# A change to a kernel

A Trainium2 kernel in raw Bass. Each change is traced through the code before it is run; then its result is given, and at the end why.

## The inputs

From the reference program:

~~~python
D_MODEL = 1024
BATCH = 1
SEQ = 256
DEPTH = 1
N_HEADS = 8
HEAD_DIM = 64
ATTN_WIDTH = N_HEADS * HEAD_DIM
ROPE_THETA = 10000.0
MOBA_BLOCK = 256
MOBA_TOPK = 3
Q_CHUNK = 64
SSM_GROUP_SIZE = 16
SSM_GROUPS = 32
SSM_WIDTH = SSM_GROUPS * SSM_GROUP_SIZE
SSM_STATE = 64
DT_MIN = 0.001
DT_MAX = 0.1
IN_WIDTH = SSM_WIDTH + 3 * ATTN_WIDTH + 2 * D_MODEL
N_EXPERTS = 32
TOP_K = 4
D_FF = D_MODEL
SWIGLU_ALPHA = 1.702
SWIGLU_LIMIT = 7.0
MOE_BLOCK = 128
NORM_EPS = 1e-6
NEG_INF = -1e30
DEPTH_2 = 2
NEG_INF_2 = -1e30
TINY = 1e-30
D_FF_2 = 2816
Q_BLOCK = 128
MLA_HEADS = 8
MLA_NOPE = 64
MLA_ROPE = 32
MLA_V = 64
MLA_Q_LORA = 256
MLA_KV_LORA = 128
GLA_HEADS = 4
GLA_DK = 64
GLA_DV = 128
GLA_GATE_RANK = 16
GLA_GATE_TAU = 16.0
GLA_CHUNK = 64
NSA_HEADS = 16
NSA_KV_GROUPS = 4
NSA_HEAD_DIM = 64
NSA_CMP_LEN = 32
NSA_CMP_STRIDE = 16
NSA_CMP_HIDDEN = 128
NSA_SEL_LEN = 64
NSA_TOP_N = 16
NSA_WINDOW = 512
NSA_Q_BLOCK = 64
NSA_FORCE_SCORE = 1e4
HY_IN = sum(HY_SPLITS)
def setup_inputs(seed=0):
    out = dict(first_inputs(seed))
    for name, value in second_inputs(seed + 1).items():
        if name != "x":
            out[name + "_2"] = value
    return out
def setup_inputs(seed=0):
    import zlib
    import numpy as np
    out = dict(_drawn_inputs(seed))
    spreads = {}
    factors = {'ffn_post_g': 3.179,
     'ssm_lam_re': 200.0,
     'b_gate': 8.0,
     'b_up': 8.0,
     'b_down': 8.0,
     'ffn_norm_2': 3.745,
     'mix_norm_2': 3.271,
     'mla_q_norm_2': 8.0,
     'mla_kv_norm_2': 8.0,
     'gla_b_a_2': 3.35,
     'gla_out_norm_2': 7.688,
     'nsa_pos_k_2': 21.42,
     'final_norm_2': 22.846,
     'nsa_pos_v_2': 23.142,
     'ssm_c_re': 4.657}
    for name, (base, spread) in spreads.items():
        noise = np.random.default_rng([zlib.crc32(name.encode()), seed]).standard_normal(out[name].shape)
        drawn = base * np.exp(spread * noise) if base else spread * noise
        out[name] = jnp.asarray(drawn.astype(out[name].dtype))
    for name, factor in factors.items():
        out[name] = (out[name] * factor).astype(out[name].dtype)
    return out
~~~

## The kernel

This version passes the check below. Parts that the changes do not touch are left out, as marked.

~~~python
from contextlib import ExitStack
import numpy as np
import concourse.bass as bass
from concourse import mybir
F32 = mybir.dt.float32
I32 = mybir.dt.int32
ALU = mybir.AluOpType
ACT = mybir.ActivationFunctionType
AX_X = mybir.AxisListType.X
P = 128
S = 256
TT = S // P
D = 1024
KT = D // P
# ... lines 15 to 17 left out
E = 32
TOP_K = 4
DFF = 1024
DFF2 = 2816
STEP_COLS = 256
STEP_TILES = STEP_COLS // P
# ... lines 24 to 29 stand in the diff
SSM_G, SSM_C, SSM_N = 32, 16, 64
SSM_W = SSM_G * SSM_C
SSM_TILES = SSM_G * SSM_N // P
SSM_Q = 4
HEADS, HD = 8, 64
# ... lines 35 to 37 left out
GLA_H, GLA_DK, GLA_DV, GLA_RANK, GLA_TAU, CHUNK = 4, 64, 128, 16, 16.0, 64
NCH = S // CHUNK
NSA_H, NSA_G = 16, 4
CMP_LEN, CMP_STRIDE, CMP_HID = 32, 16, 128
N_CMP = (S - CMP_LEN) // CMP_STRIDE + 1
SLOT = STEP_WIDTH
# ... lines 44 to 50 left out
TURN = 6.283185
PARAMS = [("c", KT), ("lam_re", SSM_TILES), ("lam_im", SSM_TILES), ("log_dt", SSM_TILES), ("d_skip", SSM_W // P),
# ... lines 53 to 59 stand in the diff
          ("e", 4, "inv_freq_64", 32)]
def offsets(table):
    at, out = 0, {}
# ... lines 63 to 66 left out
PARAM_AT, PARAM_W = offsets(PARAMS)
CONST_AT, CONST_W = offsets(CONSTS)
ANGLE_AT, ANGLE_W = offsets([(n, w) for n, _, _, w in ANGLES])
ADA_COLS = 768
ADA_UNITS = 16
ADA_N = ADA_COLS // 2
HYA = Q_LORA + KV_LORA + MLA_ROPE + GLA_RANK
SIGNALS = """small_loaded rows_loaded step_dve step_act step_pool phase_end
 cond_sig cond_ready ada_ready ada_act ada_dve
 sumsq meansq root xn_ready xT_ready hT_act hT_dve x_ready
 proj_ready proj_act proj_dve rope_dve rope_pool
 ssm_prep_act ssm_prep_dve trig_arg trig_done table_free bu_ready bu_read rotated ssm_y_ready ssm_y_read gelu_in gelu_done glu_ready glu_sig ys_ready
# ... lines 79 to 86 stand in the diff
 out_ready out_read final_loaded stored arena_free""".split()
class Steps:
    def __init__(self, engine, sem):
        self.engine, self.sem, self.n = engine, sem, 0
    def mark(self, instruction):
        instruction.then_inc(self.sem, 1)
        self.n += 1
        return instruction
    def wait(self):
        self.engine.wait_ge(self.sem, self.n)
class Item:
    def __init__(self, src, width, slot, free, landed):
        self.src, self.width, self.slot, self.free, self.landed = src, width, slot, free, landed
class Unit:
    def __init__(self, kind, first, last, at, dv, gate=None, q=None, k=None, v=None, p=None, out=None):
        self.kind, self.first, self.last, self.at, self.dv, self.gate = kind, first, last, at, dv, gate
# ... lines 103 to 110 stand in the diff
        nonlocal turn
        slot = turn % 3
        turn += 1
        landed[slot] += 16
        plan[name] = Item(src, width, slot, freed[slot], landed[slot])
        order.append(plan[name])
        freed[slot] = done
# ... lines 118 to 124 left out
    for j in range(4):
        item(f"merge{j}", ("merge", j), SLOT, (sig["merge_ready"], 2 * j + 2))
# ... lines 127 to 140 stand in the diff
    for j in range(4):
        item(f"hy{j}", ("hy_in", j), HYA * KT if j == 0 else 4096, (sig["proj_ready"], 8 + 2 * j + 2))
# ... lines 143 to 148 left out
        item(f"nsa{j}", ("nsa_in", j), 4096, (sig["proj_ready"], 16 + 2 * j + 2))
    item("nsa_c", ("nsa_c", 0), 4096 + 384 + 128, (sig["cmp_kv"], 2))
# ... lines 151 to 157 stand in the diff
def con(k, name, a=None, b=None):
    lo, hi = CONST_AT[name]
    return k["consts"][:, lo + (a or 0):(lo + b if b is not None else hi)]
# ... lines 161 to 164 left out
def end_phase(k, eng, n):
    eng.drain().then_inc(k["sig"]["phase_end"], 1)
    eng.wait_ge(k["sig"]["phase_end"], 4 * n)
def ada_scalar(k, act):
    s = k["sig"]
    act.wait_ge(s["small_loaded"], 64)
    act.activation(k["cond"][:, 0:KT], par(k, "c"), ACT.Sigmoid).then_inc(s["cond_sig"], 1)
    for u in range(0, ADA_UNITS, 2):
        act.wait_ge(s["ada_ready"], u + 1)
        act.activation(k["rows"][:, u * ADA_N:(u + 1) * ADA_N], k["ps"][u % 4][:, 0:ADA_N], ACT.Copy).then_inc(s["ada_act"], 1)
def ada_vector(k, dve):
# ... lines 176 to 178 left out
    k["vs"].mark(dve.tensor_tensor(k["cond"][:, KT:2 * KT], k["cond"][:, 0:KT], par(k, "c"), ALU.mult))
    k["vs"].mark(dve.memset(k["one_row"][:, :], 1.0))
# ... lines 181 to 188 stand in the diff
    dve.wait_ge(s["ada_dve"], 8)
# ... lines 190 to 195 left out
            k["vs"].mark(dve.scalar_tensor_tensor(out=r, in0=r, scalar=1.0, in1=g, op0=ALU.add, op1=ALU.mult))
        else:
            k["vs"].mark(dve.tensor_tensor(r, r, g, ALU.mult))
    k["vs"].wait()
    dve.drain().then_inc(s["x_ready"], 1)
def ada_tensor(k, pe):
# ... lines 202 to 204 left out
    for u in range(ADA_UNITS):
        j, half = divmod(u, 2)
        it = k["plan"][f"ada{j}"]
        if half == 0:
            pe.wait_ge(k["landed"][it.slot], it.landed)
        if u >= 4:
            pe.wait_ge(s["ada_act"] if u % 2 == 0 else s["ada_dve"], (u - 4) // 2 + 1)
        bank = k["ps"][u % 4][:, 0:ADA_N]
        pe.matmul(bank, k["one_row"][0:1, :], k["ada_b"][0:1, u * ADA_N:(u + 1) * ADA_N], start=True, stop=False)
        for kt in range(KT):
            at = kt * ADA_COLS + half * ADA_N
# ... lines 216 to 219 left out
    vs = k["vs"]
# ... lines 221 to 224 left out
        lo, hi = ANGLE_AT[name]
# ... lines 226 to 236 left out
        vs.mark(dve.scalar_tensor_tensor(out=ang, in0=turns, scalar=-part, in1=ang, op0=ALU.mult, op1=ALU.add))
# ... lines 238 to 252 left out
def norm_scalar(k, act, i, gain):
# ... lines 254 to 259 left out
    for b in range(2):
        act.wait_ge(s["xT_ready"], 4 * i + b + 1)
        for kk in range(2):
            kt = 2 * b + kk
            src = k["ps"][b][:, kk * S:(kk + 1) * S]
            if gain is None:
                ins = act.activation(k["hT"][:, kt, :], src, ACT.Copy)
            else:
                ins = act.activation(k["hT"][:, kt, :], src, ACT.Copy, scale=gain[:, kt:kt + 1])
# ... lines 269 to 271 left out
    vs = k["vs"]
# ... lines 273 to 280 left out
            dve.tensor_scalar(k["xn"][:, t, :], k["x"][:, t, :], r, None, ALU.mult).then_inc(s["xn_ready"], 1)
        else:
            g, sh = rows
            vs.mark(dve.scalar_tensor_tensor(out=k["xn"][:, t, :], in0=k["x"][:, t, :], scalar=r, in1=g, op0=ALU.mult, op1=ALU.mult))
            vs.wait()
            dve.tensor_tensor(k["xn"][:, t, :], k["xn"][:, t, :], sh, ALU.add).then_inc(s["xn_ready"], 1)
# ... lines 287 to 289 left out
            ins = dve.tensor_copy(k["hT"][:, 2 * b:2 * b + 2, :].rearrange("p a b -> p (a b)"), k["ps"][b][:, :])
# ... lines 291 to 293 left out
                ins = dve.tensor_scalar(k["hT"][:, kt, :], k["ps"][b][:, kk * S:(kk + 1) * S], gain[:, kt:kt + 1], None, ALU.mult)
# ... lines 295 to 326 left out
        bank = k["ps"][u % 4][:, 0:d.shape[1]]
# ... lines 328 to 336 left out
        for ff in range(2):
# ... lines 338 to 346 left out
    lo, hi = src[:, :, 0:half], src[:, :, half:2 * half]
# ... lines 348 to 356 left out
    lo, hi = ANGLE_AT[name]
    return table[0:p, lo:hi]
def ssm_prep_vector(k, dve):
    s, vs, w = k["sig"], k["vs"], k["ssm_small"]
# ... lines 361 to 431 left out
    time = spread(con(k, "time"), SSM_Q)
# ... lines 433 to 437 left out
        lo = spread_last(k["ssm_small"][:, 7 * n + q * SSM_Q:7 * n + (q + 1) * SSM_Q], S)
# ... lines 439 to 466 left out
    s, vs = k["sig"], k["vs"]
# ... lines 468 to 503 left out
    lo = PARAM_AT["d_skip"][0]
# ... lines 505 to 539 left out
        for ff in range(2):
# ... lines 541 to 562 left out
        k["vs"].mark(dve.tensor_tensor(y, y, k["ssm_sig"][:, b, :], ALU.mult))
# ... lines 564 to 570 left out
        for src, n, col in pieces:
# ... lines 572 to 581 left out
        src = k["ps"][b % 4][0:n, 0:cols]
# ... lines 583 to 610 left out
        bank = k["ps"][u.full % 2]
# ... lines 612 to 616 left out
        bank = k["ps"][2 + u.all % 2]
# ... lines 618 to 648 left out
    s, vs = k["sig"], k["vs"]
# ... lines 650 to 686 left out
        for t, (lo, hi) in enumerate(((0, P), (P, 3 * P))):
# ... lines 688 to 707 left out
        lo = HD * (h % 2)
# ... lines 709 to 718 left out
        lo = MLA_V * (h % 2)
# ... lines 720 to 729 left out
        lo, g = HD * (h % 2), h // (NSA_H // NSA_G)
# ... lines 731 to 743 left out
def merge_tensor(k, pe):
    s = k["sig"]
    pe.wait_ge(s["o_copied"], HEADS)
    for m in range(4):
# ... lines 748 to 750 left out
        for ff in range(2):
# ... lines 752 to 754 left out
            gate, branch = k["ps"][2 * (u % 2)], k["ps"][2 * (u % 2) + 1]
            for g in range(2):
                for kt in range(KT):
                    at = (g * KT + kt) * 256 + ff * P
                    pe.matmul(gate[:, g * S:(g + 1) * S], w[:, at:at + P], k["hT"][:, kt, :], start=kt == 0, stop=kt == KT - 1)
                for kt in range(4):
                    at = 4096 + (g * 4 + kt) * 256 + ff * P
# ... lines 762 to 772 left out
    s, vs = k["sig"], k["vs"]
# ... lines 774 to 776 left out
        vs.mark(dve.tensor_tensor(m, m, k["ps"][2 * (u % 2) + 1][:, :], ALU.mult))
        vs.wait()
        dve.tensor_tensor(k["catT"][:, u, :], m[:, 0:S], m[:, S:2 * S], ALU.add).then_inc(s["merged"], 1)
def out_tensor(k, pe, names, base, src):
    s = k["sig"]
    for half, name in enumerate(names):
        it = k["plan"][name]
        pe.wait_ge(k["landed"][it.slot], it.landed)
        for t in range(TT):
            bank = k["ps"][4 + 2 * half + t]
# ... lines 787 to 789 left out
def post_norm_scalar(k, act, sem, sem_at, src, done, base):
    s = k["sig"]
    for u in range(4):
        if sem is not None:
            act.wait_ge(sem, sem_at[u])
        half, t = divmod(u, 2)
# ... lines 796 to 799 left out
def post_norm_vector(k, dve, src, done, base, row):
    s, vs = k["sig"], k["vs"]
# ... lines 802 to 804 left out
    dve.tensor_scalar(k["ss"][:, 2:4], k["ss"][:, 0:2], 1.0 / D, EPS, ALU.mult, ALU.add).then_inc(s["post_mean"], 1)
    dve.wait_ge(s["post_root"], base + 1)
    vs.mark(dve.reciprocal(k["ss"][:, 4:6], k["ss"][:, 2:4]))
    vs.wait()
    for u in range(4):
        half, t = divmod(u, 2)
        g = k["rows"][:, row * D + half * 512:row * D + (half + 1) * 512]
        x = k["x"][:, t, half * 512:(half + 1) * 512]
        vs.mark(dve.scalar_tensor_tensor(out=k["fold"][:, :], in0=src(half, t), scalar=k["ss"][:, 4 + t:5 + t], in1=g, op0=ALU.mult, op1=ALU.mult))
# ... lines 814 to 816 left out
    dve.drain().then_inc(s["x_ready"], 1)
def router_tensor(k, pe):
    s = k["sig"]
    lo = PARAM_AT["router_w"][0]
    for t in range(TT):
# ... lines 822 to 827 stand in the diff
    mm.then_inc(s["weights_T"], 1)
    pe.wait_ge(s["weights_T_done"], 1)
    pe.wait_ge(s["tie_loaded"], 32)
    for half in range(2):
        for t in range(TT):
            mm = pe.matmul(k["ps"][2 * half + t][:, :], k["wT"][0:E, t * P:(t + 1) * P], k["b_down"][0:E, half * 512:(half + 1) * 512], start=True, stop=True)
    mm.then_inc(s["y_init"], 1)
def router_vector(k, dve):
    s, vs = k["sig"], k["vs"]
    dve.wait_ge(s["router_ready"], 1)
    lg = k["logits"]
    for t in range(TT):
        vs.mark(dve.tensor_tensor(lg[:, t, :], k["ps"][4][:, t * E:(t + 1) * E], par(k, "router_b"), ALU.add))
# ... lines 841 to 844 left out
    dve.tensor_scalar(k["stat"][:, 0, 2:4], k["stat"][:, 0, 0:2], -1.0, None, ALU.mult).then_inc(s["router_in"], 1)
    dve.wait_ge(s["tie_loaded"], 32)
    for t in range(TT):
        mine, other = spread_last(lg[:, t, :], E), spread(lg[:, t, :], E)
        vs.mark(dve.tensor_tensor(k["rank_eq"][:, :, :], other, mine, ALU.is_equal))
        vs.mark(dve.tensor_tensor(k["rank_gt"][:, :, :], other, mine, ALU.is_gt))
        vs.wait()
        vs.mark(dve.tensor_tensor(k["rank_eq"][:, :, :], k["rank_eq"][:, :, :], k["tie"][:, :, :], ALU.mult))
        vs.wait()
        vs.mark(dve.tensor_tensor(k["rank_gt"][:, :, :], k["rank_gt"][:, :, :], k["rank_eq"][:, :, :], ALU.add))
# ... lines 855 to 860 stand in the diff
    vs.wait()
# ... lines 862 to 866 left out
    for t in range(TT):
# ... lines 868 to 879 stand in the diff
    for t in range(TT):
        act.activation(k["wexp"][:, t, :], k["logits"][:, t, :], ACT.Exp, bias=k["stat"][:, 0, 2 + t:3 + t]).then_inc(s["router_exp"], 1)
def gate_up(k, pe, n, slot, parity, landed):
    s = k["sig"]
    w = k["ring"][slot]
    pe.wait_ge(k["landed"][slot], landed)
    pe.wait_ge(s["gu_drained"], n + 1)
    for g in range(2):
        bank = k["ps"][2 * parity + g]
        for ff in range(STEP_TILES):
            for kt in range(KT):
                at = g * STEP_GATE + kt * STEP_COLS + ff * P
                mm = pe.matmul(bank[:, ff * S:(ff + 1) * S], w[:, at:at + P], k["hT"][:, kt, :], start=kt == 0, stop=kt == KT - 1)
    mm.then_inc(s["gu_ready"], 1)
def down(k, pe, n, slot, parity, first, last):
    s = k["sig"]
    w = k["ring"][slot]
    pe.wait_ge(s["act_ready"], n + 2)
    for ff in range(STEP_TILES):
        for t in range(TT):
            for half in range(2):
                at = 2 * STEP_GATE + ff * D + half * 512
# ... lines 902 to 983 stand in the diff
    gu(0)
    for m in range(FFN_STEPS):
        if m + 1 < FFN_STEPS:
            gu(m + 1)
# ... lines 988 to 1000 stand in the diff
        dve.drain().then_inc(s["gu_drained"], 1)
    dve.wait_ge(s["down_done"], 2 + base + FFN_STEPS)
    for u in range(4):
        half, t = divmod(u, 2)
        x = k["x"][:, t, half * 512:(half + 1) * 512]
        vs.mark(dve.scalar_tensor_tensor(out=x, in0=k["ps"][4 + u][:, :], scalar=0.5, in1=x, op0=ALU.mult, op1=ALU.add))
    vs.wait()
# ... lines 1008 to 1014 stand in the diff
        if m >= 1:
            act.wait_ge(s["act_ready"], n + 1)
        act.activation(k["sg"][:, :], k["ps"][2 * (n % 2)][:, :], ACT.Sigmoid).then_inc(s["sig_ready"], 1)
def add_out_vector(k, dve, base):
    s, vs = k["sig"], k["vs"]
    for u in range(4):
        half, t = divmod(u, 2)
        dve.wait_ge(s["out_ready"], base + u + 1)
        x = k["x"][:, t, half * 512:(half + 1) * 512]
        vs.mark(dve.tensor_tensor(x, x, k["ps"][4 + u][:, :], ALU.add))
    vs.wait()
    dve.drain().then_inc(s["x_ready"], 1)
# ... lines 1027 to 1032 left out
        for c, (lo, w) in enumerate(((0, Q_LORA), (Q_LORA, KV_LORA))):
# ... lines 1034 to 1038 left out
    s, vs = k["sig"], k["vs"]
# ... lines 1040 to 1046 left out
        for c, (lo, w) in enumerate(((0, Q_LORA), (Q_LORA, KV_LORA))):
# ... lines 1048 to 1053 left out
    lo = PARAM_AT["q_norm"][0]
# ... lines 1055 to 1060 left out
def lora_tensor(k, pe):
# ... lines 1062 to 1065 left out
    for t in range(TT):
        for i in range(4):
# ... lines 1068 to 1074 left out
            else:
                at = 2 * 768 + (i - 2) * 512
# ... lines 1077 to 1113 left out
    at = (2 * t + h // 2) * P
# ... lines 1115 to 1119 left out
        mm = pe.matmul(k["ps"][6][:, c * S:(c + 1) * S], k["params"][0:GLA_RANK, wa + c * P:wa + (c + 1) * P], k["gaT"][0:GLA_RANK, :], start=True, stop=True)
# ... lines 1121 to 1127 left out
        lo = 64 * hh
# ... lines 1129 to 1157 left out
    s, vs = k["sig"], k["vs"]
# ... lines 1159 to 1162 left out
        vs.mark(dve.tensor_scalar(z[:, c, :], k["ps"][6][:, c * S:(c + 1) * S], k["params"][:, ba + c:ba + c + 1], None, ALU.add))
# ... lines 1164 to 1179 left out
        last = b[:, :, CHUNK - 1:CHUNK].to_broadcast([P, NCH, CHUNK])
# ... lines 1181 to 1259 left out
def cmp_tensor(k, pe):
# ... lines 1261 to 1265 left out
        for kt in range(KT):
# ... lines 1267 to 1270 left out
        lo = 64 * c
# ... lines 1272 to 1283 left out
        mm = pe.transpose(k["ps"][4][:, g * N_CMP:(g + 1) * N_CMP], k["kcmp"][0:N_CMP, g, :, :].rearrange("p a b -> p (a b)"), con(k, "ident")[0:N_CMP, 0:N_CMP])
# ... lines 1285 to 1287 left out
    for odd in range(2):
        for n in range(NSA_H):
            t, h = n // 8, n % 8 * 2 + odd
            lo, g = HD * odd, h // (NSA_H // NSA_G)
            at = n * N_CMP
# ... lines 1293 to 1295 left out
    s, vs = k["sig"], k["vs"]
# ... lines 1297 to 1317 left out
    add, one = con(k, "cmp_add"), con(k, "cmp_one")
# ... lines 1319 to 1345 left out
def cmp_scalar(k, act):
    s = k["sig"]
    act.wait_ge(s["gate_in"], 1)
    act.activation(k["gates"][:, :, :].rearrange("p a b -> p (a b)"), k["ps"][6][:, 0:96], ACT.Sigmoid).then_inc(s["gate_sig"], 1)
    for c in range(2):
        act.wait_ge(s["cmp_h"], c + 1)
        act.activation(k["hidT"][:, c, :], k["ps"][4 + c][:, 0:NSA_G * N_CMP], ACT.Sigmoid).then_inc(s["cmp_sig"], 1)
# ... lines 1353 to 1355 left out
def program(nc, src, out):
    ctx = ExitStack()
    with ctx:
        def sem(name):
# ... lines 1360 to 1367 stand in the diff
            k[name] = t
            return t
        ring = [place(ctx, f"slot{i}", [P, SLOT]) for i in range(3)]
# ... lines 1371 to 1375 left out
        work = place(ctx, "work", [P, 2560])
# ... lines 1377 to 1427 left out
        first = dict(k)
        moe = ExitStack()
# ... lines 1430 to 1432 left out
        place(moe, "rank_eq", [P, E, E])
        place(moe, "rank_gt", [P, E, E])
# ... lines 1435 to 1444 stand in the diff
            target[name] = stack.enter_context(nc.sbuf_tensor(f"{name}_{'h' if target is second else 'n'}", shape, F32))
# ... lines 1446 to 1476 left out
        last = ExitStack()
# ... lines 1478 to 1482 left out
        lo = PARAM_AT["ffn_g"][0]
        for q in range(4):
            gain["ffn", q] = k["params"][:, lo + q * KT:lo + (q + 1) * KT]
        lo = PARAM_AT["mix_g"][0]
# ... lines 1487 to 1489 left out
        qk_jobs = [[(k["xn"][:, t, (2 * b + c) * P:(2 * b + c + 1) * P], P, (2 * c + t) * P) for c in range(2) for t in range(TT)] for b in range(4)]
# ... lines 1491 to 1497 stand in the diff
                for it in items:
                    if it.free is not None:
                        sp.wait_ge(*it.free)
# ... lines 1501 to 1507 stand in the diff
            sp.wait_ge(k["sig"]["stored"], 16)
        @block.scalar
        def _(act):
# ... lines 1511 to 1513 left out
            act.dma_start(k["params"][:, :], src["params"]).then_inc(s["small_loaded"], 16)
            act.dma_start(k["consts"][:, :], src["consts"]).then_inc(s["small_loaded"], 16)
            act.dma_start(k["posi"][:, :], src["pos"]).then_inc(s["small_loaded"], 16)
# ... lines 1517 to 1522 stand in the diff
            norm_scalar(f, act, 0, None)
            end_phase(k, act, 1)
            act.wait_ge(s["proj_ready"], 1)
            act.activation(f["uT"][:, 0:2, :].rearrange("p a b -> p (a b)"), k["ps"][0][:, :], ACT.Copy).then_inc(s["proj_act"], 1)
# ... lines 1527 to 1534 left out
            act.dma_start(f["tie"][:, :, :], src["tie"]).then_inc(s["tie_loaded"], 16)
# ... lines 1536 to 1543 stand in the diff
            ffn_scalar(k, act, 0)
# ... lines 1545 to 1575 left out
        def _(dve):
            s = k["sig"]
            for each in (k, f, second, third):
                each["vs"] = Steps(dve, s["step_dve"]) if each is k else k["vs"]
# ... lines 1580 to 1582 left out
            dve.drain().then_inc(s["ssm_prep_dve"], 1)
# ... lines 1584 to 1591 left out
            dve.drain().then_inc(s["rope_dve"], 1)
# ... lines 1593 to 1599 left out
            end_phase(k, dve, 3)
# ... lines 1601 to 1607 stand in the diff
            ffn_vector(k, dve, 0)
# ... lines 1609 to 1638 left out
            dve.tensor_scalar(k["ss"][:, 2:4], k["ss"][:, 0:2], 1.0 / D, EPS, ALU.mult, ALU.add).then_inc(s["meansq"], 1)
# ... lines 1640 to 1643 left out
            for t in range(TT):
                dve.scalar_tensor_tensor(out=k["xn"][:, t, :], in0=k["x"][:, t, :], scalar=k["ss"][:, 4 + t:5 + t], in1=k["final_row"][:, :], op0=ALU.mult, op1=ALU.mult)\
                   .then_inc(s["xn_ready"], 1)
# ... lines 1647 to 1653 stand in the diff
            u_tensor(f, pe)
            project_tensor(f, pe, ["w_qkv0", "w_qkv1", "w_qkv2"], 2, [512] * 3, k["hT"], KT, 0)
# ... lines 1656 to 1664 left out
            out_tensor(f, pe, ["w_out0", "w_out1"], 0, f["catT"])
# ... lines 1666 to 1672 stand in the diff
            norm_tensor(k, pe, 3)
            project_tensor(second, pe, [f"hy{j}" for j in range(4)], 8, [HYA, 512, 512, 512], k["hT"], KT, 8)
# ... lines 1675 to 1699 left out
            project_tensor(third, pe, [f"nsa{j}" for j in range(5)], 16, [512] * 5, k["hT"], KT, 16)
# ... lines 1701 to 1755 left out
def column_items(w, cols):
    return np.stack([flat(by_tile(w[:, a:a + cols])) for a in range(0, w.shape[1], cols)])
def constants():
# ... lines 1759 to 1764 stand in the diff
    c["inv_freq_32"] = np.broadcast_to(np.power(np.float32(10000.0), -np.arange(16, dtype=np.float32) / np.float32(16)), (P, 16))
    c["time"] = np.broadcast_to(np.arange(S, dtype=np.float32), (P, S))
# ... lines 1767 to 1774 left out
    tie = np.broadcast_to((e[None, :] < e[:, None]).astype(np.float32), (P, E, E))
    return np.ascontiguousarray(packed), np.ascontiguousarray(tie)
def layout(a):
# ... lines 1778 to 1793 left out
    b_gu = np.stack([w["b_gate"].reshape(E, KT, P), w["b_up"].reshape(E, KT, P)], axis=2)
    params = {
# ... lines 1796 to 1821 left out
    arr["moe"] = np.concatenate([ffn_steps(w["w_gate"][e], w["w_up"][e], w["w_down"][e]) for e in range(E)])
# ... lines 1823 to 1843 left out
def kernel(**inputs):
# ... lines 1845 to 1848 left out
    src = {n: nc.dram_tensor(f"in_{n}", v.shape, mybir.dt.from_np(v.dtype), kind="ExternalInput").ap() for n, v in arrays.items()}
# ... lines 1850 to 1853 left out
~~~

## The check

Each version is built for the chip and then run in the instruction-level simulator with its race detector on. The run must end, and the outputs must be finite and agree with the reference within bounds. A version can fail by a data race, a semaphore race, a deadlock, NaN or inf, wrong values, a read of memory that it has not written, or a refusal by the build. The simulator fills memory that was never written with NaN and refuses most reads of bytes that still belong to an earlier tile.

## Change 1, to the kernel above

~~~diff
--- before.py
+++ after.py
@@ -24,6 +24,7 @@
 STEP_GATE = KT * STEP_COLS
 STEP_WIDTH = 2 * STEP_GATE + STEP_TILES * D
 MOE_STEPS = DFF // STEP_COLS
+MOE_SLOTS = P
 FFN_STEPS = DFF2 // STEP_COLS
 ALPHA = 1.702
 LIMIT = 7.0
@@ -53,7 +54,7 @@
           ("router_b", E), ("ffn_g", 4 * KT), ("mix_g", 2 * KT), ("q_norm", Q_LORA // P), ("kv_norm", 1),
           ("b_a", 2), ("out_norm", GLA_DV), ("w_a2", GLA_H * GLA_DK), ("pos_kv", CMP_LEN),
           ("ct_re", SSM_TILES * 32), ("ct_im", SSM_TILES * 32), ("router_w", KT * E), ("b_gu", E * 16)]
-CONSTS = [("ident", P), ("causal", 3 * P), ("inv_freq_64", 32), ("inv_freq_32", 16), ("time", S),
+CONSTS = [("ident", P), ("causal", 3 * P), ("before", P), ("inv_freq_64", 32), ("inv_freq_32", 16), ("time", S),
           ("gla_mask", P), ("gla_keep", S), ("cmp_add", TT * N_CMP), ("cmp_one", TT * N_CMP)]
 ANGLES = [("a0", 0, "inv_freq_64", 32), ("a1", 1, "inv_freq_64", 32), ("b0", 2, "inv_freq_64", 32),
           ("b1", 3, "inv_freq_64", 32), ("m0", 2, "inv_freq_32", 16), ("m1", 3, "inv_freq_32", 16),
@@ -79,8 +80,9 @@
  heads_T heads_T_act heads_T_dve score_ready masked negmax exp_done p_norm pT_ready pT_copied o_ready o_copied
  merge_ready merge_sig merged
  mix_square moe_square post_mean post_root
- router_ready router_exp router_in weights_ready weights_T weights_T_done y_init tie_loaded
- gu_ready gu_drained gate_ready sig_ready swi_step act_ready down_done y_drained
+ router_ready router_exp router_in weights_ready weights_T weights_T_done y_init y_kept tie_loaded chosen places_ready flag_ready
+ moe_ones moe_weighed moe_xe moe_xe_read moe_wT moe_wT_read moe_gu moe_gu_read moe_gate moe_sig moe_step moe_act moe_down moe_y_read moe_share moe_added moe_tensor_done moe_done
+ gu_ready gu_drained sig_ready swi_step act_ready down_done
  angles_ready lora_ready lora_act lora_dve lora_sq lora_mean lora_root lora_n mla_dve mla_pool
  gla_pre gla_abs gla_soft gla_arg gla_exp gla_ready gla_kdec gla_kdec_read gla_kv gla_state gla_A gla_A_read gla_o gla_sq gla_mean gla_root gla_silu gla_out
  nsa_dve nsa_pool gate_in gate_sig cmp_blk cmp_h cmp_sig cmp_hid cmp_kv cmp_k cmp_kT cmp_kT_read cmp_score cmp_arg cmp_exp cmp_p
@@ -103,8 +105,8 @@
         self.q, self.k, self.v, self.p, self.out = q, k, v, p, out
         self.all = self.full = self.head = None
 def plan_ring(sig):
-    freed = [None] * 4
-    landed = [0] * 4
+    freed = [None] * 3
+    landed = [0] * 3
     plan, order = {}, []
     turn = 0
     def item(name, src, width, done):
@@ -127,14 +129,12 @@
     for j in range(2):
         item(f"w_out{j}", ("w_out", j), 4096, (sig["out_ready"], 2 * j + 2))
     before = list(order)
-    moe = Item("moe", SLOT, None, [freed[0], freed[1], freed[2], (sig["arena_free"], 1)], [x + 16 for x in landed])
-    for s in range(4):
-        landed[s] += 16 * E
-        freed[s] = (sig["down_done"], 2 + 4 * (E - 1) + s + 1)
+    moe_free = [freed[0], freed[1], freed[2], (sig["arena_free"], 1)]
+    freed = [(sig["moe_tensor_done"], 1)] * 4
     order.clear()
     turn = 0
     def ffn(q):
-        base = 2 + E * MOE_STEPS + FFN_STEPS * q
+        base = 2 + FFN_STEPS * q
         for m in range(FFN_STEPS):
             item(f"ffn{q}_{m}", ("ffn", q * FFN_STEPS + m), SLOT, (sig["down_done"], base + m + 1))
     ffn(0)
@@ -151,7 +151,7 @@
     for j in range(2):
         item(f"nsa_out{j}", ("nsa_out", j), 4096, (sig["out_ready"], 8 + 2 * j + 2))
     ffn(3)
-    return plan, before, moe, order
+    return plan, before, moe_free, order
 def par(k, name, a=None, b=None):
     lo, hi = PARAM_AT[name]
     return k["params"][:, lo + (a or 0):(lo + b if b is not None else hi)]
@@ -181,8 +181,8 @@
     k["vs"].mark(dve.memset(k["quarter"][:, :], float(np.float32(TURN * 0.25))))
     k["vs"].wait()
     dve.tensor_copy(k["cond_wide"][:, :, :], spread_last(k["cond"][:, KT:2 * KT], P)).then_inc(s["cond_ready"], 1)
-    dve.drain().then_inc(s["gu_drained"], 2)
-    dve.drain().then_inc(s["act_ready"], 1)
+    for name, ahead in (("gu_drained", 2), ("act_ready", 1), ("moe_gu_read", 2), ("moe_act", 1), ("moe_added", 4)):
+        dve.drain().then_inc(s[name], ahead)
     for u in range(1, ADA_UNITS, 2):
         dve.wait_ge(s["ada_ready"], u + 1)
         dve.tensor_copy(k["rows"][:, u * ADA_N:(u + 1) * ADA_N], k["ps"][u % 4][:, 0:ADA_N]).then_inc(s["ada_dve"], 1)
@@ -822,6 +822,14 @@
         for kt in range(KT):
             mm = pe.matmul(k["ps"][4][:, t * E:(t + 1) * E], k["hT"][:, kt, t * P:(t + 1) * P], k["params"][:, lo + kt * E:lo + (kt + 1) * E], start=kt == 0, stop=kt == KT - 1)
     mm.then_inc(s["router_ready"], 1)
+    pe.wait_ge(s["chosen"], 1)
+    bank = k["ps"][6]
+    pe.matmul(bank[:, 0:E], con(k, "before"), k["chosen"][:, 0, :], start=True, stop=True)
+    pe.matmul(bank[:, E:2 * E], con(k, "before"), k["chosen"][:, 1, :], start=True, stop=False)
+    pe.matmul(bank[:, E:2 * E], k["one_row"][:, :], k["chosen"][:, 0, :], start=False, stop=True)
+    for t in range(TT):
+        mm = pe.matmul(bank[:, 2 * E:3 * E], k["one_row"][:, :], k["chosen"][:, t, :], start=t == 0, stop=t == TT - 1)
+    mm.then_inc(s["places_ready"], 1)
     pe.wait_ge(s["weights_ready"], 1)
     for t in range(TT):
         mm = pe.transpose(k["ps"][5][0:E, t * P:(t + 1) * P], k["wtok"][:, t, :], con(k, "ident"))
@@ -855,6 +863,7 @@
         vs.wait()
         vs.mark(dve.tensor_reduce(k["rank"][:, t, :], k["rank_gt"][:, :, :], AX_X, ALU.add))
         vs.wait()
+    dve.tensor_scalar(k["chosen"][:, :, :], k["rank"][:, :, :], TOP_K - 0.5, None, ALU.is_lt).then_inc(s["chosen"], 1)
     dve.wait_ge(s["router_exp"], 2)
     for t in range(TT):
         vs.mark(dve.scalar_tensor_tensor(out=k["wtok"][:, t, :], in0=k["rank"][:, t, :], scalar=TOP_K - 0.5, in1=k["wexp"][:, t, :], op0=ALU.is_lt, op1=ALU.mult))
@@ -868,12 +877,21 @@
         vs.mark(dve.tensor_scalar(k["wtok"][:, t, :], k["wtok"][:, t, :], k["stat"][:, 0, 6 + t:7 + t], None, ALU.mult))
     vs.wait()
     dve.drain().then_inc(s["weights_ready"], 1)
+    dve.wait_ge(s["places_ready"], 1)
+    for t in range(TT):
+        vs.mark(dve.scalar_tensor_tensor(out=k["place"][:, t, :], in0=k["ps"][6][:, t * E:(t + 1) * E], scalar=1.0, in1=k["chosen"][:, t, :], op0=ALU.add, op1=ALU.mult))
+    vs.mark(dve.tensor_reduce(k["most"][:, 0:1], k["ps"][6][:, 2 * E:3 * E], AX_X, ALU.max))
+    vs.wait()
+    for t in range(TT):
+        vs.mark(dve.tensor_scalar(k["place"][:, t, :], k["place"][:, t, :], 1.0, None, ALU.subtract))
+    dve.tensor_scalar(k["crowded"][:, :], k["most"][:, 0:1], MOE_SLOTS + 0.5, None, ALU.is_gt).then_inc(s["flag_ready"], 1)
+    vs.wait()
     dve.wait_ge(s["weights_T"], 1)
     dve.tensor_copy(k["wT"][0:E, :], k["ps"][5][0:E, 0:S]).then_inc(s["weights_T_done"], 1)
     dve.wait_ge(s["y_init"], 1)
     for half in range(2):
         for t in range(TT):
-            dve.tensor_copy(k["xn"][:, t, half * 512:(half + 1) * 512], k["ps"][2 * half + t][:, :]).then_inc(s["y_drained"], 1)
+            dve.tensor_copy(k["total"][:, t, half * 512:(half + 1) * 512], k["ps"][2 * half + t][:, :]).then_inc(s["y_kept"], 1)
 def router_scalar(k, act):
     s = k["sig"]
     act.wait_ge(s["router_in"], 1)
@@ -902,82 +920,205 @@
                 mm = pe.matmul(k["ps"][4 + 2 * half + t][:, :], k["act"][:, parity, ff, t * P:(t + 1) * P], w[:, at:at + 512],
                                start=first and ff == 0, stop=last and ff == STEP_TILES - 1)
     mm.then_inc(s["down_done"], 1)
-def moe_tensor(k, pe):
-    s = k["sig"]
-    base = k["moe"].landed
-    def gu(e, i):
-        gate_up(k, pe, 4 * e + i, i, i % 2, base[i] + 16 * e)
-    def dn(e, i):
+def crowded(k, eng):
+    eng.wait_ge(k["sig"]["flag_ready"], 1)
+    return eng.value_load(k["crowded"][0:1, 0:1], min_val=0, max_val=1)
+def sweeps(k, eng, sweep):
+    sweep(k, eng, 0)
+    flag = crowded(k, eng)
+    with eng.If(flag > 0):
+        sweep(k, eng, 1)
+def moe_tensor(k, pe, again):
+    s = k["sig"]
+    def gather(e):
+        c = e + E * again
+        pe.wait_ge(s["moe_ones"], c + 1)
+        pe.wait_ge(s["moe_xe_read"], 2 * c + 2)
+        for kt in range(KT):
+            for t in range(TT):
+                mm = pe.matmul(k["ps"][4 + kt // 4][:, kt % 4 * P:(kt % 4 + 1) * P], k["xn"][:, t, kt * P:(kt + 1) * P], k["ones"][:, t, :], start=t == 0, stop=t == TT - 1)
+        mm.then_inc(s["moe_xe"], 1)
+    def turn_weights(e):
+        c = e + E * again
+        pe.wait_ge(s["moe_weighed"], c + 1)
+        pe.wait_ge(s["moe_added"], 4 * c + 4)
+        for t in range(TT):
+            mm = pe.transpose(k["ps"][6][:, t * P:(t + 1) * P], k["share"][:, t, :], con(k, "ident"))
+        mm.then_inc(s["moe_wT"], 1)
+    def bring_back(e, t):
+        c = e + E * again
+        if t == 0:
+            pe.wait_ge(s["moe_wT_read"], c + 1)
+            pe.wait_ge(s["moe_y_read"], 2 * c + 4)
+        pe.wait_ge(s["moe_added"], 4 * c + 4 + 2 * t)
+        for half in range(2):
+            mm = pe.matmul(k["ps"][6 + half][:, :], k["shareT"][:, t * P:(t + 1) * P], k["y"][:, half * 512:(half + 1) * 512], start=True, stop=True)
+        mm.then_inc(s["moe_share"], 1)
+    def gate_up_step(e, i):
+        c, n = e + E * again, 4 * (e + E * again) + i
         if i == 0:
-            pe.wait_ge(s["y_drained"], 4 * e + 4)
-        down(k, pe, 4 * e + i, i, i % 2, i == 0, i == MOE_STEPS - 1)
-    pe.wait_ge(s["y_drained"], 4)
-    gu(0, 0)
-    with pe.Fori(0, E - 1) as e:
-        for i in range(MOE_STEPS):
-            if i + 1 < MOE_STEPS:
-                gu(e, i + 1)
-            else:
-                gu(e + 1, 0)
-            dn(e, i)
+            pe.wait_ge(s["moe_xe_read"], 2 * c + 4)
+        pe.wait_ge(k["moe_landed"][i], 16 * (c + 1))
+        pe.wait_ge(s["moe_gu_read"], n + 1)
+        for g in range(2):
+            for ff in range(STEP_TILES):
+                for kt in range(KT):
+                    at = g * STEP_GATE + kt * STEP_COLS + ff * P
+                    mm = pe.matmul(k["ps"][i % 2][:, (2 * g + ff) * P:(2 * g + ff + 1) * P], k["ring"][i][:, at:at + P], k["xeT"][:, kt, :], start=kt == 0, stop=kt == KT - 1)
+        mm.then_inc(s["moe_gu"], 1)
+    def down_step(e, i):
+        c, n = e + E * again, 4 * (e + E * again) + i
+        if i == 0:
+            pe.wait_ge(s["moe_y_read"], 2 * c + 2)
+        pe.wait_ge(s["moe_act"], n + 2)
+        for ff in range(STEP_TILES):
+            for half in range(2):
+                at = 2 * STEP_GATE + ff * D + half * 512
+                mm = pe.matmul(k["ps"][2 + half][:, :], k["moe_hid"][:, i % 2, ff * P:(ff + 1) * P], k["ring"][i][:, at:at + 512],
+                               start=i == 0 and ff == 0, stop=i == MOE_STEPS - 1 and ff == STEP_TILES - 1)
+        mm.then_inc(s["moe_down"], 1)
+    def expert(e, first=False, last=False):
+        gate_up_step(e, 1)
+        down_step(e, 0)
+        if not first:
+            bring_back(e - 1, 0)
+        gate_up_step(e, 2)
+        if not first:
+            bring_back(e - 1, 1)
+        down_step(e, 1)
+        gate_up_step(e, 3)
+        if not last:
+            gather(e + 1)
+        turn_weights(e)
+        down_step(e, 2)
+        if not last:
+            gate_up_step(e + 1, 0)
+        down_step(e, 3)
+    gather(0)
+    gate_up_step(0, 0)
+    expert(0, first=True)
+    with pe.Fori(1, E - 1) as e:
+        expert(e)
+    expert(E - 1, last=True)
+    bring_back(E - 1, 0)
+    bring_back(E - 1, 1)
+def moe_vector(k, dve, again):
+    s = k["sig"]
+    lo = PARAM_AT["b_gu"][0]
+    slots = con(k, "time", MOE_SLOTS * again, MOE_SLOTS * again + MOE_SLOTS)
+    def place_tokens(e):
+        c = e + E * again
+        dve.wait_ge(s["moe_xe"], c + 1)
+        for t in range(TT):
+            ins = dve.tensor_scalar(k["ones"][:, t, :], slots, k["place"][:, t, bass.ds(e, 1)], None, ALU.is_equal)
+        ins.then_inc(s["moe_ones"], 1)
+    def weigh_tokens(e):
+        c = e + E * again
+        dve.wait_ge(s["moe_wT"], c + 1)
+        for t in range(TT):
+            ins = dve.tensor_scalar(k["share"][:, t, :], slots, k["place"][:, t, bass.ds(e, 1)], k["wtok"][:, t, bass.ds(e, 1)], ALU.is_equal, ALU.mult)
+        ins.then_inc(s["moe_weighed"], 1)
+    def swiglu(e, i):
+        n = 4 * (e + E * again) + i
+        bank = k["ps"][i % 2]
+        dve.wait_ge(s["moe_gu"], n + 1)
+        dve.wait_ge(s["moe_act"], n + 1)
+        for ff in range(STEP_TILES):
+            cols, b = slice(ff * P, (ff + 1) * P), lo + e * 16 + (i * STEP_TILES + ff) * 2
+            ins = dve.tensor_scalar(k["moe_gate"][:, cols], bank[:, cols], k["params"][:, bass.ds(b, 1)], LIMIT, ALU.add, ALU.min)
+        ins.then_inc(s["moe_gate"], 1)
+        for ff in range(STEP_TILES):
+            cols, b = slice(ff * P, (ff + 1) * P), lo + e * 16 + (i * STEP_TILES + ff) * 2 + 1
+            ins = dve.tensor_scalar(k["moe_up"][:, cols], bank[:, 2 * P + ff * P:2 * P + (ff + 1) * P], k["params"][:, bass.ds(b, 1)], LIMIT, ALU.add, ALU.min)
+        ins.then_inc(s["moe_gu_read"], 1)
+        dve.wait_ge(s["moe_gu_read"], n + 3)
+        dve.tensor_scalar(k["moe_up"][:, :], k["moe_up"][:, :], -LIMIT, 1.0, ALU.max, ALU.add).then_inc(s["moe_step"], 1)
+        dve.wait_ge(s["moe_sig"], n + 1)
+        dve.tensor_tensor(k["moe_sg"][:, :], k["moe_sg"][:, :], k["moe_gate"][:, :], ALU.mult).then_inc(s["moe_step"], 1)
+        dve.wait_ge(s["moe_step"], 2 * n + 2)
+        dve.wait_ge(s["moe_down"], n + 1)
+        dve.tensor_tensor(k["moe_hid"][:, i % 2, :], k["moe_sg"][:, :], k["moe_up"][:, :], ALU.mult).then_inc(s["moe_act"], 1)
+    def add(e, t):
+        c = e + E * again
+        dve.wait_ge(s["moe_share"], 2 * c + t + 1)
+        dve.wait_ge(s["moe_added"], 4 * c + 2 * t + 4)
+        for half in range(2):
+            total = k["total"][:, t, half * 512:(half + 1) * 512]
+            dve.tensor_tensor(total, total, k["ps"][6 + half][:, :], ALU.add).then_inc(s["moe_added"], 1)
+    def expert(e, first=False, last=False):
+        swiglu(e, 1)
+        if not first:
+            add(e - 1, 0)
+        swiglu(e, 2)
+        if not first:
+            add(e - 1, 1)
+        if not last:
+            place_tokens(e + 1)
+        weigh_tokens(e)
+        swiglu(e, 3)
+        if not last:
+            swiglu(e + 1, 0)
+    place_tokens(0)
+    swiglu(0, 0)
+    expert(0, first=True)
+    with dve.Fori(1, E - 1) as e:
+        expert(e)
+    expert(E - 1, last=True)
+    add(E - 1, 0)
+    add(E - 1, 1)
+def moe_scalar(k, act, again):
+    s = k["sig"]
+    def gathered(e):
+        c = e + E * again
+        act.wait_ge(s["moe_xe"], c + 2)
+        for b in range(2):
+            act.activation(k["xeT"][:, 4 * b:4 * b + 4, :].rearrange("p a b -> p (a b)"), k["ps"][4 + b][:, :], ACT.Copy).then_inc(s["moe_xe_read"], 1)
+    def sigmoid(e, i):
+        n = 4 * (e + E * again) + i
+        act.wait_ge(s["moe_gate"], n + 1)
+        act.activation(k["moe_sg"][:, :], k["moe_gate"][:, :], ACT.Sigmoid, scale=ALPHA).then_inc(s["moe_sig"], 1)
+    def results(e):
+        c = e + E * again
+        act.wait_ge(s["moe_down"], 4 * c + 6)
+        if not (again == 0 and isinstance(e, int) and e == 0):
+            act.wait_ge(s["moe_share"], 2 * c)
+        for half in range(2):
+            act.activation(k["y"][:, half * 512:(half + 1) * 512], k["ps"][2 + half][:, :], ACT.Copy).then_inc(s["moe_y_read"], 1)
+    def expert(e, first=False, last=False):
+        if not first:
+            results(e - 1)
+        sigmoid(e, 1)
+        sigmoid(e, 2)
+        sigmoid(e, 3)
+        if not last:
+            gathered(e + 1)
+        act.wait_ge(s["moe_wT"], e + E * again + 2)
+        act.activation(k["shareT"][:, :], k["ps"][6][:, 0:S], ACT.Copy).then_inc(s["moe_wT_read"], 1)
+        if not last:
+            sigmoid(e + 1, 0)
+    gathered(0)
+    sigmoid(0, 0)
+    expert(0, first=True)
+    with act.Fori(1, E - 1) as e:
+        expert(e)
+    expert(E - 1, last=True)
+    results(E - 1)
+def moe_sync(k, sp, again):
+    s = k["sig"]
+    def load(e, i):
+        sp.dma_start(k["ring"][i][:, :], k["src"]["moe"][bass.ds(4 * e + i, 1), :, :].rearrange("o p n -> (o p) n")).then_inc(k["moe_landed"][i], 16)
     for i in range(MOE_STEPS):
-        if i + 1 < MOE_STEPS:
-            gu(E - 1, i + 1)
-        dn(E - 1, i)
-def moe_vector(k, dve):
-    s = k["sig"]
-    lo = PARAM_AT["b_gu"][0]
-    with dve.Fori(0, E) as e:
-        for i in range(MOE_STEPS):
-            n = 4 * e + i
-            par_ = i % 2
-            dve.wait_ge(s["gu_ready"], n + 1)
-            dve.wait_ge(s["act_ready"], n + 1)
-            for ff in range(STEP_TILES):
-                b = lo + e * 16 + (i * STEP_TILES + ff) * 2
-                cols = slice(ff * S, (ff + 1) * S)
-                gate = dve.tensor_scalar(k["gate"][:, cols], k["ps"][2 * par_][:, cols], k["params"][:, bass.ds(b, 1)], LIMIT, ALU.add, ALU.min)
-                if ff == STEP_TILES - 1:
-                    gate.then_inc(s["gate_ready"], 1)
-            for ff in range(STEP_TILES):
-                b = lo + e * 16 + (i * STEP_TILES + ff) * 2 + 1
-                cols = slice(ff * S, (ff + 1) * S)
-                up = dve.tensor_scalar(k["up"][:, cols], k["ps"][2 * par_ + 1][:, cols], k["params"][:, bass.ds(b, 1)], LIMIT, ALU.add, ALU.min)
-                if ff == STEP_TILES - 1:
-                    up.then_inc(s["gu_drained"], 1)
-            dve.wait_ge(s["gu_drained"], n + 3)
-            dve.tensor_scalar(k["up"][:, :], k["up"][:, :], -LIMIT, 1.0, ALU.max, ALU.add).then_inc(s["swi_step"], 1)
-            dve.wait_ge(s["sig_ready"], n + 1)
-            dve.tensor_tensor(k["sg"][:, :], k["sg"][:, :], k["gate"][:, :], ALU.mult).then_inc(s["swi_step"], 1)
-            dve.wait_ge(s["swi_step"], 2 * n + 2)
-            dve.wait_ge(s["down_done"], n + 1)
-            dve.tensor_tensor(k["act"][:, par_, :, :].rearrange("p a b -> p (a b)"), k["sg"][:, :], k["up"][:, :], ALU.mult).then_inc(s["act_ready"], 1)
-        dve.wait_ge(s["down_done"], 4 * e + 6)
-        dve.wait_ge(s["y_drained"], 4 * e + 4)
-        for half in range(2):
-            for t in range(TT):
-                acc = k["xn"][:, t, half * 512:(half + 1) * 512]
-                dve.scalar_tensor_tensor(out=acc, in0=k["ps"][4 + 2 * half + t][:, :], scalar=k["wtok"][:, t, bass.ds(e, 1)], in1=acc,
-                                         op0=ALU.mult, op1=ALU.add).then_inc(s["y_drained"], 1)
-def moe_scalar(k, act):
-    s = k["sig"]
-    with act.Fori(0, E * MOE_STEPS) as n:
-        act.wait_ge(s["gate_ready"], n + 1)
-        act.activation(k["sg"][:, :], k["gate"][:, :], ACT.Sigmoid, scale=ALPHA).then_inc(s["sig_ready"], 1)
-def moe_sync(k, sp):
-    s = k["sig"]
-    def load(e, i):
-        sp.dma_start(k["ring"][i][:, :], k["src"]["moe"][bass.ds(4 * e + i, 1), :, :].rearrange("o p n -> (o p) n")).then_inc(k["landed"][i], 16)
-    for i in range(MOE_STEPS):
-        if k["moe"].free[i] is not None:
-            sp.wait_ge(*k["moe"].free[i])
+        if again:
+            sp.wait_ge(s["moe_down"], 4 * E + i - 1)
+        elif k["moe_free"][i] is not None:
+            sp.wait_ge(*k["moe_free"][i])
         load(0, i)
     with sp.Fori(1, E) as e:
         for i in range(MOE_STEPS):
-            sp.wait_ge(s["down_done"], 4 * e + i - 1)
+            sp.wait_ge(s["moe_down"], 4 * (e + E * again) + i - 1)
             load(e, i)
 def ffn_tensor(k, pe, q):
-    base = E * MOE_STEPS + FFN_STEPS * q
+    base = FFN_STEPS * q
     items = [k["plan"][f"ffn{q}_{m}"] for m in range(FFN_STEPS)]
     def gu(m):
         gate_up(k, pe, base + m, items[m].slot, (base + m) % 2, items[m].landed)
@@ -988,13 +1129,13 @@
         down(k, pe, base + m, items[m].slot, (base + m) % 2, m == 0, m == FFN_STEPS - 1)
 def ffn_vector(k, dve, q):
     s, vs = k["sig"], k["vs"]
-    base = E * MOE_STEPS + FFN_STEPS * q
+    base = FFN_STEPS * q
     for m in range(FFN_STEPS):
         n = base + m
         par_ = n % 2
         dve.wait_ge(s["sig_ready"], n + 1)
         dve.tensor_tensor(k["sg"][:, :], k["sg"][:, :], k["ps"][2 * par_][:, :], ALU.mult).then_inc(s["swi_step"], 1)
-        dve.wait_ge(s["swi_step"], 2 * E * MOE_STEPS + (n - E * MOE_STEPS) + 1)
+        dve.wait_ge(s["swi_step"], n + 1)
         dve.wait_ge(s["down_done"], n + 1)
         dve.tensor_tensor(k["act"][:, par_, :, :].rearrange("p a b -> p (a b)"), k["sg"][:, :], k["ps"][2 * par_ + 1][:, :], ALU.mult).then_inc(s["act_ready"], 1)
         dve.wait_ge(s["act_ready"], n + 2)
@@ -1008,7 +1149,7 @@
     dve.drain().then_inc(s["x_ready"], 1)
 def ffn_scalar(k, act, q):
     s = k["sig"]
-    base = E * MOE_STEPS + FFN_STEPS * q
+    base = FFN_STEPS * q
     for m in range(FFN_STEPS):
         n = base + m
         act.wait_ge(s["gu_ready"], n + 1)
@@ -1360,8 +1501,9 @@
             return ctx.enter_context(nc.semaphore(name))
         k = {"src": src}
         k["sig"] = {n: sem(n) for n in SIGNALS}
-        k["landed"] = [sem(f"landed{i}") for i in range(4)]
-        k["plan"], before, k["moe"], after = plan_ring(k["sig"])
+        k["landed"] = [sem(f"landed{i}") for i in range(3)]
+        k["moe_landed"] = [sem(f"moe_landed{i}") for i in range(MOE_STEPS)]
+        k["plan"], before, k["moe_free"], after = plan_ring(k["sig"])
         k["ps"] = [ctx.enter_context(nc.psum_tensor(f"bank{i}", [P, 512], F32)) for i in range(8)]
         def place(stack, name, shape, dt=F32):
             t = stack.enter_context(nc.sbuf_tensor(name, shape, dt))
@@ -1435,10 +1577,23 @@
         for name in ("logits", "rank", "wexp"):
             place(moe, name, [P, TT, E])
         place(moe, "wT", [P, S])
+        for name in ("chosen", "place"):
+            place(moe, name, [P, TT, E])
+        place(moe, "most", [P, 1])
+        place(moe, "crowded", [P, 1], I32)
+        place(moe, "ones", [P, TT, MOE_SLOTS])
+        place(moe, "share", [P, TT, MOE_SLOTS])
+        place(moe, "shareT", [P, S])
+        place(moe, "xeT", [P, KT, MOE_SLOTS])
+        place(moe, "y", [P, D])
+        k["moe_hid"] = work[:, 0:512].rearrange("p (a b) -> p a b", a=2)
+        k["moe_gate"], k["moe_sg"], k["moe_up"] = work[:, 1024:1280], work[:, 1536:1792], work[:, 2048:2304]
+        k["total"] = k["hT"][:, :, :].rearrange("p a b -> p (a b)").rearrange("p (t d) -> p t d", t=TT)
         moe.close()
         one.close()
         k["ring"] = first["ring"] = ring
-        first.update({n: k[n] for n in ("tie", "b_down", "rank_eq", "rank_gt", "logits", "rank", "wexp", "wT")})
+        first.update({n: k[n] for n in ("tie", "b_down", "rank_eq", "rank_gt", "logits", "rank", "wexp", "wT", "chosen", "place", "most", "crowded",
+                                          "ones", "share", "shareT", "xeT", "y", "moe_hid", "moe_gate", "moe_sg", "moe_up", "total")})
         hy = ExitStack()
         second = dict(k)
         def place2(stack, target, name, shape):
@@ -1491,7 +1646,7 @@
         qk_reads = [(f["qkT"][:, 2 * b:2 * b + 2, :].rearrange("p a b -> p (a b)"), P, 2 * S) for b in range(4)]
         qkv_dst = [f["qk"][:, :, 0:512], f["qk"][:, :, 512:1024], f["v"]]
         mix_bank = lambda half, t: k["ps"][4 + 2 * half + t][:, :]
-        moe_rows = lambda half, t: k["xn"][:, t, half * 512:(half + 1) * 512]
+        moe_rows = lambda half, t: f["total"][:, t, half * 512:(half + 1) * 512]
         @block.sync
         def _(sp):
             def stream(items):
@@ -1501,7 +1656,7 @@
                     name, i = it.src
                     sp.dma_start(k["ring"][it.slot][:, 0:it.width], src[name][i, :, 0:it.width]).then_inc(k["landed"][it.slot], 16)
             stream(before)
-            moe_sync(k, sp)
+            sweeps(f, sp, moe_sync)
             stream(after)
             sp.wait_ge(k["sig"]["xn_ready"], 2 * 8 + 2)
             sp.dma_start(out.rearrange("o (t p) d -> p (o t) d", p=P), k["xn"][:, :, :]).then_inc(k["sig"]["stored"], 16)
@@ -1517,6 +1672,8 @@
             act.dma_start(k["x"][:, :, :], src["x"].rearrange("o (t p) d -> p (o t) d", p=P)).then_inc(s["small_loaded"], 16)
             act.dma_start(f["ada_b"][0:1, :], src["ada_b"]).then_inc(s["rows_loaded"], 16)
             act.dma_start(f["gains"][:, :, :], src["gains"]).then_inc(s["rows_loaded"], 16)
+            for name in ("moe_xe_read", "moe_y_read"):
+                act.drain().then_inc(s[name], 2)
             ada_scalar(f, act)
             angles_scalar(f, act)
             ssm_prep_scalar(f, act)
@@ -1536,8 +1693,8 @@
             act.dma_start(f["b_down"][0:E, :], src["b_down"]).then_inc(s["tie_loaded"], 16)
             norm_scalar(f, act, 1, None)
             router_scalar(f, act)
-            moe_scalar(f, act)
-            act.wait_ge(s["y_drained"], 4 * E + 4)
+            sweeps(f, act, moe_scalar)
+            act.wait_ge(s["moe_done"], 1)
             post_norm_scalar(f, act, None, None, moe_rows, s["moe_square"], 1)
             end_phase(k, act, 4)
             norm_scalar(k, act, 2, gain["ffn", 0])
@@ -1601,7 +1758,9 @@
             dve.drain().then_inc(s["arena_free"], 1)
             norm_vector(f, dve, 1, None, (f["rows"][:, 4 * D:5 * D], f["rows"][:, 3 * D:4 * D]))
             router_vector(f, dve)
-            moe_vector(f, dve)
+            sweeps(f, dve, moe_vector)
+            dve.drain().then_inc(s["moe_done"], 1)
+            dve.wait_ge(s["moe_done"], 1)
             post_norm_vector(f, dve, moe_rows, s["moe_square"], 1, 5)
             end_phase(k, dve, 4)
             norm_vector(k, dve, 2, gain["ffn", 0])
@@ -1647,7 +1806,8 @@
         @block.tensor
         def _(pe):
             s = k["sig"]
-            pe.drain().then_inc(s["down_done"], 2)
+            for name, ahead in (("down_done", 2), ("moe_down", 2), ("moe_xe", 1), ("moe_wT", 1)):
+                pe.drain().then_inc(s[name], ahead)
             ada_tensor(f, pe)
             norm_tensor(k, pe, 0)
             end_phase(k, pe, 1)
@@ -1666,7 +1826,9 @@
             end_phase(k, pe, 3)
             norm_tensor(k, pe, 1)
             router_tensor(f, pe)
-            moe_tensor(f, pe)
+            pe.wait_ge(s["y_kept"], 4)
+            sweeps(f, pe, moe_tensor)
+            pe.drain().then_inc(s["moe_tensor_done"], 1)
             end_phase(k, pe, 4)
             norm_tensor(k, pe, 2)
             ffn_tensor(k, pe, 0)
@@ -1759,6 +1921,7 @@
     c = {}
     i, j = np.arange(P)[:, None], np.arange(P)[None, :]
     c["ident"] = (i == j).astype(np.float32)
+    c["before"] = (i < j).astype(np.float32)
     tri = np.where(j <= i, 0.0, NEG).astype(np.float32)
     c["causal"] = np.concatenate([tri, np.zeros((P, P), np.float32), tri], axis=1)
     c["inv_freq_64"] = np.broadcast_to(np.power(np.float32(10000.0), -np.arange(32, dtype=np.float32) / np.float32(32)), (P, 32))
~~~

### Trace

1. The hunks in order.
 - Constants: adds `MOE_SLOTS = P` and a `before` table of 128 columns; about 20 semaphores are added, and `y_drained` and `gate_ready` go.
 - `plan_ring`: three slots; `moe_free`; later items free on `moe_tensor_done`; ffn `base` drops `E * MOE_STEPS`.
 - `ada_vector`: head starts for `moe_gu_read` 2, `moe_act` 1, `moe_added` 4.
 - Router: `chosen`, ranks in bank 6, `place`, `most`, `crowded`; the initial sum goes to `total` (a view of `hT`) instead of `xn`.
 - MoE on PE, DVE, ACT and SP is rewritten as gather, expert, scatter, with an optional second sweep.
 - ffn counters are rebased; new tiles are placed in the `moe` stack; the blocks get head starts and `sweeps`.

2. Router arithmetic. `before[i,j] = i < j` as the stationary operand gives, for token j, the chosen tokens before it. For t=1 the group `start=True, stop=False` then `start=False, stop=True` adds tile 0's total. The three column groups of bank 6 run one after another, so each `start` clears only bits of finished groups; the Trainium skill's PSUM page says that the clear covers bits, not data. `place` = (rank+1)*chosen-1, so unchosen tokens hold -1 and match no slot. `vs.wait()` stands before the subtract and before the flag, and again after. Closed.

3. Does PE read a valid `one_row`? The lines use `k["one_row"][:, :]` with K=128. The printed `memset(k["one_row"][:, :], 1.0)` fills all of it, and the older use slices `[0:1, :]`, which fits a 128-row tile. Its placement line is left out, so its shape and lifetime are unsettled.

4. Does `total` overwrite a live `hT`? The router matmuls read `hT` and precede `y_init` in PE order; that page states that matmuls complete in order. DVE waits `y_init` before copying. Experts now read `xn`, which nobody writes any more until the next phase. 8*256 = 2*1024 elements, so the view fits. PE waits `y_kept` 4 before banks 0 to 3 are reused.

5. Shapes. Gather: `xn[:, t, 128 features]` by `ones[:, t, 128 slots]` gives features by slots, eight groups of 512 bytes over banks 4 and 5. Gate and up: four 128-column groups fill one bank exactly. Down: `moe_hid` slots as M, 512 columns, banks 2 and 3. Scatter: `shareT` [slots, tokens] by `y` [slots, 512], banks 6 and 7. Bias `b_down` came in through `y_init`. Empty slots get finite values and share 0.

6. Gather counters. `moe_xe` starts at 1, `moe_xe_read` at 2. Expert 0: `place_tokens` needs `moe_xe` 1, gather needs `moe_ones` 1 and `moe_xe_read` 2; ACT needs `moe_xe` 2; `gate_up_step(0,0)` needs `moe_xe_read` 4. Expert 5: `place_tokens` needs 6, that is gather 4 finished; gather needs 12 = 2+10. Expert 31: ACT needs 33. Writing `xeT` for e+1 follows `gather(e+1)`, which stands after `gate_up_step(e,3)` on PE, so the last readers are done.

7. Swiglu counters, step n. PE needs `moe_gu_read` n+1: head start 2 means step n-2 is drained, the same bank. DVE needs `moe_act` n+1, all earlier products, before overwriting `moe_gate`, then `moe_gu_read` n+3 for its own `moe_up`, `moe_sig` n+1, `moe_step` 2n+2, and `moe_down` n+1, i.e. down n-2 finished with this half of `moe_hid`. `down_step` needs `moe_act` n+2. At n=0: 1, 1, 3, 1, 2, 1, 2. At n=127: 128, 128, 130, 128, 256, 128, 129. They agree.

8. Results and scatter. `results(e)` needs `moe_down` 4c+6 = 2+4(c+1), and `moe_share` 2c before rewriting `y`. For e=0 this runs inside the loop with a register, where the wait is for 0 and harmless. `down_step(e,0)` needs `moe_y_read` 2c+2, so banks 2 and 3 are drained. `bring_back(e,0)` needs `moe_y_read` 2c+4, `moe_wT_read` c+1, `moe_added` 4c+4; t=1 needs 4c+6, both halves of t=0. `add(e,t)` needs `moe_share` 2c+t+1. `turn_weights(e)` needs 4c+4, all sums of e-1, so bank 6 is free; `shareT` is rewritten only after that transpose, hence after the scatter reads.

9. Can engines lock? For a middle expert PE runs gu1, down0, bring0, gu2, bring1, down1, gu3, gather, turn, down2, gu0 of the next, down3. DVE runs swi1, add0, swi2, add1, place, weigh, swi3, swi0 of the next. `bring_back(e-1,1)` needs add0, which needs swi1, which needs gu1: all earlier. gather needs place, behind swi2, which needs gu2 and down0. swi3 needs down1; the next swi0 needs down2; gu0 of the next needs ACT's copy, after sigmoid 3, whose gu3 is earlier and whose DVE part needs no later PE work. ACT's `moe_wT` wait needs only `turn_weights`. No cycle.

10. Loads. `load(e,i)` waits `moe_down` 4e+i-1 = 2+4(e-1)+i+1, the previous reader of that slot; `moe_landed[i]` has one transfer outstanding and the consumer waits 16(c+1). The second sweep starts at 4E+i-1, the same formula with c=32. Later ring items wait `moe_tensor_done`, set by a drain after both sweeps.

11. The branch. `crowded` is written once by DVE with `flag_ready`; four engines wait 1 and load it. All see the same value, so counts stay paired: sweep 1 begins at `moe_xe_read` 66 = 2+64. SP's read precedes its own `stream(after)`, whose loads the next phases depend on, so reuse of that memory is ordered behind it.

12. ffn rebasing. `gu_drained` 2, `act_ready` 1 and `down_done` 2 are now consumed by the ffn alone; `swi_step` n+1 counts one per step; the plan's base is 2+FFN_STEPS*q and matches. `post_norm` reads `f["total"]` after `moe_done`, and no printed line still uses the removed semaphores.

13. Space. The new tiles are about 11.8 KiB a partition (`xeT` and `y` 4 KiB each, three of 1 KiB) plus 0.5 KiB of constants; the total cannot be formed from printed lines.

14. Weighing. No counter, bank or shape fails. The riskiest new access is the reuse of bank 6 by transposes and scatter, closed by `pe.wait_ge(s["moe_added"], 4 * c + 4)` and `moe_wT_read`. What remains open is the unprinted placement of `one_row` and space. A pass is the forecast.

Verdict before the run: it passes the check (chance of passing: 75 in 100).

### Result

The version passed the check.

## Why change 1 passed

A near version failed with a data race:

~~~text
RaceCondition: Single-core race (core 0)
READ(share) without proper synchronization with prior op WRITE(share) which is DVE instruction #387, but this READ is only synchronized with DVE instructions through #386.
Prior Instruction I-2100 : DVE TensorScalarPtr wait:S[moe_wT]>=1 out=[dt.float32@share_set:[[256, 128], [1, 128]]] in=[dt.float32@consts_set+688:[[1388, 128], [1, 128]], dt.float32@place_set:[[64, 128], [1, 1]], dt.float32@wtok_set:[[64, 128], [1, 1]]] op0=AluOpType.is_equal reverse0=False op1=AluOpType.mult reverse1=False apply_transpose=False is_tensor_scalar_addr=False is_scalar_tensor_tensor=False is_tensor_tensor_scan=False negate_second_output=False 
[cut]
~~~

From that version to this one:

~~~diff
--- before.py
+++ after.py
@@ -82,5 +82,5 @@
  mix_square moe_square post_mean post_root
  router_ready router_exp router_in weights_ready weights_T weights_T_done y_init y_kept tie_loaded chosen places_ready flag_ready
- moe_ones moe_xe moe_xe_read moe_wT moe_wT_read moe_gu moe_gu_read moe_gate moe_sig moe_step moe_act moe_down moe_y_read moe_share moe_added moe_tensor_done moe_done
+ moe_ones moe_weighed moe_xe moe_xe_read moe_wT moe_wT_read moe_gu moe_gu_read moe_gate moe_sig moe_step moe_act moe_down moe_y_read moe_share moe_added moe_tensor_done moe_done
  gu_ready gu_drained sig_ready swi_step act_ready down_done
  angles_ready lora_ready lora_act lora_dve lora_sq lora_mean lora_root lora_n mla_dve mla_pool
@@ -941,4 +941,5 @@
     def turn_weights(e):
         c = e + E * again
+        pe.wait_ge(s["moe_weighed"], c + 1)
         pe.wait_ge(s["moe_added"], 4 * c + 4)
         for t in range(TT):
@@ -1017,8 +1018,7 @@
         for t in range(TT):
             ins = dve.tensor_scalar(k["share"][:, t, :], slots, k["place"][:, t, bass.ds(e, 1)], k["wtok"][:, t, bass.ds(e, 1)], ALU.is_equal, ALU.mult)
-        ins.then_inc(s["moe_step"], 1)
+        ins.then_inc(s["moe_weighed"], 1)
     def swiglu(e, i):
         n = 4 * (e + E * again) + i
-        steps = 2 * n + e + E * again
         bank = k["ps"][i % 2]
         dve.wait_ge(s["moe_gu"], n + 1)
@@ -1036,5 +1036,5 @@
         dve.wait_ge(s["moe_sig"], n + 1)
         dve.tensor_tensor(k["moe_sg"][:, :], k["moe_sg"][:, :], k["moe_gate"][:, :], ALU.mult).then_inc(s["moe_step"], 1)
-        dve.wait_ge(s["moe_step"], steps + 2 + (1 if i == 3 else 0))
+        dve.wait_ge(s["moe_step"], 2 * n + 2)
         dve.wait_ge(s["moe_down"], n + 1)
         dve.tensor_tensor(k["moe_hid"][:, i % 2, :], k["moe_sg"][:, :], k["moe_up"][:, :], ALU.mult).then_inc(s["moe_act"], 1)
~~~

The handoff most easily lost is `share`: DVE writes it in `weigh_tokens`, PE reads it in `turn_weights`. The line that keeps it right is `pe.wait_ge(s["moe_weighed"], c + 1)`. The counter starts at 0, gains one per expert after the second `tensor_scalar`, and nothing else raises it, so c + 1 means both halves for expert c are written. In reverse, `dve.wait_ge(s["moe_wT"], c + 1)`, with its head start of 1, holds the rewrite until the previous transposes are done.

The near version incremented `moe_step` there, and PE waited only for `moe_added` 4c+4, which covers the sums of earlier experts and, for expert 0, is met by the head start. The message names the write: `S[moe_wT]>=1`, `out` on `share_set`, DVE #387. The unsynchronized read is likely the expert 0 transpose on PE, and #386 is likely the last `place_tokens(1)` write, since PE had waited `moe_ones` 2 in `gather(1)`. Sharing `moe_step` also forced `steps + 2 + (1 if i == 3 else 0)`; the passing version returns to `2 * n + 2`.

The deciding rule comes from the code and the message: a cross-engine read needs a wait covering its producer. The Trainium skill's architecture page agrees: engines run in parallel and synchronize only through semaphores. The passing version on a chip: not run.

The trace in hindsight. The forecast was right, but the deciding handoff was never tested. Step 8 covers `turn_weights` with "needs 4c+4, all sums of e-1"; true, yet the near version kept that wait and raced. `moe_weighed` appears in no step, so the writer of `share` was not traced to its reader, and step 14 ranks bank 6 as the riskiest access.

Step 13 is false: "about 11.8 KiB" should be 11.5 KiB: 4096 + 4096 + 3072 + 512 + 8 = 11784 bytes before padding. The other recounted values in steps 6 to 11 hold. Step 3 rested on the left-out placement of `one_row` and step 13 on unprinted totals; the pass settles both doubts for the build and simulator.

To carry over. When one engine newly writes a buffer for another to read, find the wait in the reader that synchronizes it with the writer through that very write; a wait whose counted increments all come before the write, such as the one here that frees the output bank, does not cover it.
